# A change to a kernel

A Trainium2 kernel in Tile for eight cores. Each change is traced through the code before it is run; then its result is given, and at the end why.

## The inputs

From the reference program:

~~~python
D_MODEL = 1024
BATCH = 1
SEQ = 1024
DEPTH = 1
A_HEADS = 4
A_HEAD_DIM = 64
A_WIDTH = A_HEADS * A_HEAD_DIM
IDX_HEADS = 4
IDX_DIM = 64
TOPK_MAX = 256
B_GROUPS = 4
B_WIDTH = 256
B_GROUP_DIM = B_WIDTH // B_GROUPS
CHUNK = 128
C_HEADS = 4
C_HEAD_DIM = 32
C_V_DIM = 2 * C_HEAD_DIM
C_WIDTH = C_HEADS * C_V_DIM
N_BRANCH = 3
D_FF = 4 * D_MODEL
Q_BLOCK = 128
EPS = 1e-6
NEG = -1e30
IN_SIZES = (
    A_WIDTH, A_WIDTH, A_WIDTH,
    IDX_HEADS * IDX_DIM, IDX_DIM, IDX_HEADS,
    2 * B_WIDTH,
    C_HEADS * 2 * C_HEAD_DIM,
    C_HEADS * 2 * C_HEAD_DIM,
    C_WIDTH,
    N_BRANCH * D_MODEL,
)
N_IN = sum(IN_SIZES)
kernel_name = "hybrid_dsa_gmlp_diffattn_gated"
_first_inputs = setup_float32
_narrow_inputs = setup_float32
~~~

The reference program's inputs, by name, type and shape, before any split over the cores:

~~~text
x: bfloat16 [1, 1024, 1024]
attn_norm_g: bfloat16 [1, 1024]
w_in: bfloat16 [1, 1024, 5444]
idx_k_norm_g: bfloat16 [1, 64]
idx_k_norm_b: bfloat16 [1, 64]
sgu_norm_g: bfloat16 [1, 256]
sgu_norm_b: bfloat16 [1, 256]
sgu_w_s: bfloat16 [1, 4, 128, 128]
sgu_b_s: bfloat16 [1, 4, 128]
diff_lambda: bfloat16 [1, 4, 32]
diff_subln_g: bfloat16 [1, 64]
w_branch_a: bfloat16 [1, 256, 1024]
w_branch_b: bfloat16 [1, 256, 1024]
w_branch_c: bfloat16 [1, 256, 1024]
w_out: bfloat16 [1, 1024, 1024]
mlp_norm_g: bfloat16 [1, 1024]
w_ff1: bfloat16 [1, 1024, 4096]
w_ff2: bfloat16 [1, 4096, 1024]
final_norm_g: bfloat16 [1024]
~~~

## The kernel

This version passes the check below.

~~~python
import math
import numpy as np
import ml_dtypes
import concourse.bass as bass
import concourse.tile as tile
from concourse import mybir
from concourse.libnrt import PhysicalAddress, get_dma_mask_from_physical, logical_to_physical_core_id
from concourse.masks import make_identity
F32 = mybir.dt.float32
F16 = mybir.dt.float16
BF = mybir.dt.bfloat16
I16 = mybir.dt.int16
AF = mybir.ActivationFunctionType
OP = mybir.AluOpType
AX = mybir.AxisListType
ALL = [list(range(8))]
EPS = 1e-6
NEGV = -(2.0 ** 100)
UT, UK = 2.0 ** 60, 2.0 ** 80
def input_shard_spec():
    return {
        "x": (None, ("core_a", "core_b", "hbm"), None),
        "w_ff1": (None, None, "hbm"),
        "w_ff2": (None, None, "hbm"),
        "final_norm_g": ("hbm",),
    }
def kernel(tc, ins, outs):
    nc = tc.nc
    V, A, G, PE, SY = nc.vector, nc.scalar, nc.gpsimd, nc.tensor, nc.sync
    pos = np.arange(1024)
    cap_t = np.where(pos[None, :] <= pos[:, None], 16256.0, -16256.0)
    cap_d = nc.inline_tensor(cap_t.astype(ml_dtypes.bfloat16), name="cap_tbl")
    p = np.arange(128)
    tri_t = np.concatenate([np.where(p[None, :] <= p[:, None], 0.0, NEGV), np.where(p[None, :] >= p[:, None], 0.0, NEGV)], axis=1)
    tri_d = nc.inline_tensor(tri_t.astype(ml_dtypes.bfloat16), name="tri_tbl")
    from contextlib import ExitStack
    es = ExitStack()
    cp = es.enter_context(tc.tile_pool(name="cp", bufs=1))
    wp = es.enter_context(tc.tile_pool(name="wp", bufs=12))
    sp = es.enter_context(tc.tile_pool(name="sp", bufs=3))
    st = es.enter_context(tc.tile_pool(name="st", bufs=4))
    ps = es.enter_context(tc.psum_pool(name="ps", bufs=2))
    def after(ld, target):
        tc.add_manual_dep(ld.ins, target.ins.name, mybir.DependencyInfo(mybir.DependencyClass.Sync, mybir.DependencyReason.DATA), reason="order of loads")
    w_in = ins["w_in"][0]
    loads = []
    def ld(dst, src):
        i = SY.dma_start(out=dst, in_=src)
        loads.append(i)
        return i
    def throttle(n):
        if len(loads) > n:
            after(loads[-1], loads[-1 - n])
    def wt():
        return wp.tile([128, 8, 512], BF, name="w", tag="w")
    def wcols(t, o, a, b):
        return ld(t[:, :, o:o + b - a], w_in[:, a:b].rearrange("(k p) n -> p k n", p=128))
    xt = cp.tile([128, 1024], BF, name="xt")
    ld(xt[:], ins["x"][0])
    g12 = cp.tile([16, 128], BF, name="g12")
    ld(g12[0:8, :], ins["attn_norm_g"][0].rearrange("(k p) -> k p", p=128))
    ld(g12[8:16, :], ins["mlp_norm_g"][0].rearrange("(k p) -> k p", p=128))
    w_idx = wt()
    wcols(w_idx, 0, 768, 1092)
    w_qk = wt()
    wcols(w_qk, 0, 1604, 2116)
    kgb = cp.tile([128, 2], BF, name="kgb")
    for i in range(2):
        ld(kgb[64 * i:64 * i + 64, 0:1], ins["idx_k_norm_g"].rearrange("a d -> d a"))
        ld(kgb[64 * i:64 * i + 64, 1:2], ins["idx_k_norm_b"].rearrange("a d -> d a"))
    w_cv = wt()
    wcols(w_cv, 0, 2116, 2372)
    pid = SY.partition_id()
    tri = cp.tile([128, 2, 128], BF, name="tri")
    ld(tri[:], tri_d[:].rearrange("p (a b) -> p a b", a=2))
    wsg = cp.tile([128, 4, 128], BF, name="wsg")
    ld(wsg[:], ins["sgu_w_s"][0].rearrange("g t s -> t g s"))
    cap = sp.tile([128, 1024], BF, name="cap", tag="capeqn", bufs=1)
    ika = cp.tile([128, 8, 128], F16, name="ika")
    cr = cp.tile([128, 8, 128], F16, name="cr")
    yr = cp.tile([128, 8, 64], F16, name="yr")
    kva = sp.tile([128, 8, 520], F16, name="kva", tag="kva", bufs=1)
    hTa = [wp.tile([128, 8, 4, 128], F16, name="w", tag="w") for _ in range(2)]
    gs = wp.tile([128, 8, 3, 128], F16, name="w", tag="w")
    gt = cp.tile([128, 8, 384], F16, name="gt")
    gtb = gt[:].rearrange("p r (c t) -> p (r c) t", c=3)
    es.enter_context(tc.manual_schedule(engines={mybir.EngineType.PE, mybir.EngineType.Activation, mybir.EngineType.DVE, mybir.EngineType.Pool, mybir.EngineType.SP}))
    ecc = ExitStack()
    cc = ecc.enter_context(tc.collective(replica_groups=ALL, shared_outs=[ika[:], cr[:], yr[:], kva[:], hTa[0][:], hTa[1][:], gt[:]], sems=7))
    warm = cp.tile([128, 512], BF, name="warm")
    V.memset(warm[:], 0.5)
    kqT = cp.tile([128, 2, 8, 128], F16, name="kqT")
    qT = cp.tile([128, 4, 128], F16, name="qT")
    mpad = cp.tile([128, 8, 34], F16, name="mpad")
    G.memset(mpad[:], 0.0)
    G.memset(gs[:, 0, 0, 0:2], 0.0)
    wa0 = st.tile([128, 1], F32, name="wa0")
    A.activation(wa0[:], warm[:, 0:1], AF.Square)
    mhalf = cp.tile([128, 4], F32, name="mhalf")
    G.memset(mhalf[:], -0.5)
    idb = cp.tile([128, 128], BF, name="idb")
    make_identity(nc, idb[:])
    idf = cp.tile([128, 128], F16, name="idf")
    make_identity(nc, idf[:])
    ones = cp.tile([128, 1024], BF, name="ones")
    vaug = cp.tile([128, 8, 65], F16, name="vaug")
    kvm = cp.tile([128, 520], F16, name="kvm")
    def warmup(n, tag="O"):
        pw = ps.tile([128, 512], F32, name="pw", tag=tag)
        for _ in range(n):
            PE.matmul(pw[:], warm[:, 0:128], warm[:], start=True, stop=True)
    warmup(6)
    def rstd_of(ss, n, mul):
        m = st.tile([128, n], F32, name="rs_m", tag=f"rs_m{n}")
        V.tensor_scalar(m[:], ss, mul, EPS, OP.mult, OP.add)
        r = st.tile([128, n], F32, name="rs_r", tag=f"rs_r{n}")
        G.tensor_tensor(r[:], m[:], mhalf[:, 0:n], OP.pow)
        return r
    def rstd_two(s):
        m = st.tile([128, 1], F32, name="rs_m", tag="rs_m1")
        V.tensor_scalar(m[:], s[:, 0:1], s[:, 1:2], EPS, OP.add, OP.add)
        r = st.tile([128, 1], F32, name="rs_r", tag="rs_r1")
        G.tensor_tensor(r[:], m[:], mhalf[:, 0:1], OP.pow)
        return r
    def transpose4(src, ident, dt):
        t = ps.tile([128, 4, 128], dt, name="tp", tag="T")
        for k in range(4):
            PE.transpose(t[:, k, :], src[:, k * 128:(k + 1) * 128], ident[:])
        return t
    def bcast(ap, shape):
        return ap.to_broadcast(shape)
    j1 = sp.tile([128, 1024], BF, name="j1", tag="junk", bufs=1)
    s1 = st.tile([128, 2], F32, name="s1")
    A.activation(j1[:, 0:512], xt[:, 0:512], AF.Square, scale=1.0 / 32, accum_out=s1[:, 0:1])
    V.scalar_tensor_tensor(j1[:, 512:1024], xt[:, 512:1024], 1.0 / 1024, xt[:, 512:1024], OP.mult, OP.mult, accum_out=s1[:, 1:2])
    r1 = rstd_two(s1)
    tg = ps.tile([128, 16], BF, name="tg", tag="T")
    PE.transpose(tg[:], g12[:], idb[0:16, 0:16])
    gT = cp.tile([128, 16], F32, name="gT")
    A.copy(gT[:], tg[:])
    warmup(3)
    xh = sp.tile([128, 1024], F16, name="xh", tag="junk", bufs=1)
    V.tensor_scalar(xh[:], xt[:], r1[:], None, OP.mult)
    hT = cp.tile([128, 8, 128], F16, name="hT")
    th = [ps.tile([128, 5, 128], F16, name="th", tag="T") for _ in range(2)]
    for k in (5, 6, 7):
        PE.transpose(th[1][:, k - 5, :], xh[:, k * 128:(k + 1) * 128], idf[:])
    for k in range(5):
        PE.transpose(th[0][:, k, :], xh[:, k * 128:(k + 1) * 128], idf[:])
    for k in (5, 6, 7):
        A.activation(hT[:, k, :], th[1][:, k - 5, :], AF.Copy, scale=gT[:, k:k + 1])
    for a, b in ((0, 3), (3, 5)):
        V.tensor_tensor(hT[:, a:b, :], th[0][:, a:b, :], bcast(gT[:, a:b].unsqueeze(2), [128, b - a, 128]), OP.mult)
    pik = ps.tile([128, 512], F32, name="pik", tag="O")
    for k in range(8):
        PE.matmul(pik[:, 0:68], hT[:, k, :], w_idx[:, k, 256:324], start=(k == 0), stop=(k == 7))
    bst = st.tile([128, 6], F32, name="bst")
    V.bn_stats(bst[:], pik[:, 0:64])
    mv = st.tile([128, 2], F32, name="mv")
    V.bn_aggr(mv[:], bst[:])
    rk = rstd_of(mv[:, 1:2], 1, 1.0)
    piq = ps.tile([128, 512], F32, name="piq", tag="O")
    for c in range(2):
        for k in range(8):
            PE.matmul(piq[:, c * 128:c * 128 + 128], w_idx[:, k, c * 128:c * 128 + 128], hT[:, k, :], start=(k == 0), stop=(k == 7))
    qiT = cp.tile([128, 2, 128], F16, name="qiT")
    A.activation(qiT[:].rearrange("p c t -> p (c t)"), piq[:, 0:256], AF.Copy, scale=2.0 ** -6)
    kn = sp.tile([128, 2, 64], F16, name="kn", bufs=1)
    i_kn = V.tensor_scalar(kn[:], bcast(pik[:, 0:64].unsqueeze(1), [128, 2, 64]), mv[:, 0:1], rk[:], OP.subtract, OP.mult)
    tk = ps.tile([128, 128], F16, name="tk", tag="T")
    PE.transpose(tk[:], kn[:].rearrange("p a d -> p (a d)"), idf[:])
    pc = ps.tile([128, 512], F32, name="pc", tag="O")
    for k in range(8):
        PE.matmul(pc[:], hT[:, k, :], w_qk[:, k, :], start=(k == 0), stop=(k == 7))
    ikm = cp.tile([128, 128], F16, name="ikm")
    i_ikm = V.tensor_scalar(ikm[:], tk[:], kgb[:, 0:1], kgb[:, 1:2], OP.mult, OP.add)
    inc = cc.remote_dma_broadcast_einops(ika[:], ikm[:], remote_sem=cc.sems[0], repeat="R p f -> S p R f")
    cc.wait_inc(cc.sems[0], inc, acquire=[ika[:]])
    G.memset(kqT[:], 0.0)
    G.memset(kqT[32:34, 1, :, :], 256.0)
    G.memset(qT[:], 0.0)
    wi = cp.tile([128, 4], F32, name="wi")
    V.tensor_copy(wi[:], pik[:, 64:68])
    wa_ = st.tile([128, 1], F32, name="wa_")
    V.tensor_reduce(wa_[:], wi[:], AX.X, OP.max, apply_absolute_value=True)
    V.tensor_scalar(wa_[:], wa_[:], 1e-30, None, OP.max)
    wr_ = st.tile([128, 1], F32, name="wr_")
    V.reciprocal(wr_[:], wa_[:])
    V.tensor_scalar(wi[:], wi[:], wr_[:], None, OP.mult)
    dw = cp.tile([128, 4, 128], F16, name="dw")
    for h in range(4):
        i_dw = V.tensor_scalar(dw[:, h, :], idf[:], wi[:, h:h + 1], None, OP.mult)
    am2_ = st.tile([128, 2], F32, name="am2_")
    def dots(dst, h, n):
        b0 = 64 * (h % 2)
        PE.matmul(dst, qiT[b0:b0 + 64, h // 2, :], ika[b0:b0 + 64, 4 * n:4 * n + 4, :].rearrange("p r t -> p (r t)"), start=True, stop=True)
    rl = [[sp.tile([128, 2, 512], F16, name="rl", bufs=4) for _ in range(2)] for _ in range(2)]
    def wsum(n):
        psc = ps.tile([128, 512], F32, name="psc", tag="O")
        for h in range(4):
            PE.matmul(psc[:], dw[:, h, :], rl[n][h // 2][:, h % 2, :], start=(h == 0), stop=(h == 3))
        return psc
    pd = [ps.tile([128, 2, 512], F32, name="pd", tag="S") for _ in range(2)]
    for hp in range(2):
        for j in range(2):
            dots(pd[hp][:, j, :], 2 * hp + j, 0)
    pdt = [ps.tile([128, 512], F32, name="pdt", tag="T") for _ in range(2)]
    for j in range(2):
        dots(pdt[j][:], j, 1)
    i_r = A.activation(rl[0][1][:], pd[1][:], AF.Relu)
    A.activation(rl[1][0][:, 0, :], pdt[0][:], AF.Relu)
    pcv = ps.tile([128, 512], F32, name="pcv", tag="O")
    for k in range(8):
        PE.matmul(pcv[:, 0:256], hT[:, k, :], w_cv[:, k, 0:256], start=(k == 0), stop=(k == 7))
    cs = cp.tile([128, 8, 128], F16, name="cs")
    V.tensor_copy(cs[:, :, 0:32], pc[:, 0:256].rearrange("p (m d) -> p m d", m=8))
    V.tensor_copy(cs[:, :, 32:64], pc[:, 256:512].rearrange("p (m d) -> p m d", m=8))
    for c in range(2):
        i_cs = A.copy(cs[:, c:8:2, 64:128], pcv[:, 0:256].rearrange("p (m d) -> p m d", m=4))
    inc = cc.remote_dma_broadcast_einops(cr[:], cs[:], remote_sem=cc.sems[1], rearrange="R P S F -> S P R F")
    cc.wait_inc(cc.sems[1], inc, acquire=[cr[:]])
    after(ld(cap[:], cap_d[bass.ds(pid * 128, 128), :]), i_ikm)
    w_gs = wt()
    after(ld(w_gs[:, :, 0:384], w_in[:, bass.ds(pid * 384 + 2372, 384)].rearrange("(k p) n -> p k n", p=128)), i_ikm)
    fgr = cp.tile([1, 512], BF, name="fgr")
    ld(fgr[:], ins["final_norm_g"][:].partition_broadcast(1))
    fg = cp.tile([128, 512], BF, name="fg")
    bs4 = cp.tile([4, 128], BF, name="bs4")
    ld(bs4[:], ins["sgu_b_s"][0])
    dl = cp.tile([128, 4, 32], BF, name="dl")
    ld(dl[:], ins["diff_lambda"][0].partition_broadcast(128))
    w_uv = wt()
    aq_ = ld(w_uv[:, 0:4, :], w_in[0:512, 1092:1604].rearrange("(k p) n -> p k n", p=128))
    ld(w_uv[:, 4:8, :], w_in[512:1024, 1092:1604].rearrange("(k p) n -> p k n", p=128))
    w_aq = wt()
    wcols(w_aq, 0, 0, 512)
    w_av = wt()
    wcols(w_av, 0, 512, 768)
    vgb = cp.tile([128, 2, 256], BF, name="vgb")
    ld(vgb[:, 0, :], ins["sgu_norm_g"][0].partition_broadcast(128))
    ld(vgb[:, 1, :], ins["sgu_norm_b"][0].partition_broadcast(128))
    slg = cp.tile([128, 1], BF, name="slg")
    for i in range(2):
        ld(slg[i * 64:(i + 1) * 64, :], ins["diff_subln_g"].rearrange("a d -> d a"))
    big = []
    def big_ld(dst, src, ahead=3):
        k = dst.shape[1] // 2
        for i in range(2):
            big.append(ld(dst[:, i * k:i * k + k], src[:, i * k:i * k + k]))
            if len(big) > ahead:
                after(big[-1], big[-1 - ahead])
    def ld_br(nm):
        t = wt()
        v = t[:, 0:4, :].rearrange("p (k n) c -> p k (n c)", k=2)
        big_ld(v, ins[nm][0].rearrange("(k p) n -> p k n", p=128))
        w_br.append(v)
    w_br = []
    ld_br("w_branch_b")
    ld_br("w_branch_c")
    ld_br("w_branch_a")
    w_o = []
    for i in range(2):
        t = wt()
        big_ld(t[:], ins["w_out"][0][:, 512 * i:512 * (i + 1)].rearrange("(k p) n -> p k n", p=128))
        w_o.append(t)
    w1, w2 = [], []
    for i in range(4):
        t = wt()
        big_ld(t[:], ins["w_ff1"][0][:, 512 * i:512 * (i + 1)].rearrange("(k p) n -> p k n", p=128), 2)
        w1.append(t)
    for i in range(4):
        t = wt()
        big_ld(t[:], ins["w_ff2"][0][1024 * i:1024 * (i + 1), :].rearrange("(k p) n -> p k n", p=128), 2)
        w2.append(t)
    V.tensor_scalar(rl[0][0][:], pd[0][:], 0.0, None, OP.max)
    pd3 = ps.tile([128, 2, 512], F32, name="pd", tag="S")
    for j in range(2):
        dots(pd3[:, j, :], 2 + j, 1)
    A.activation(rl[1][0][:, 1, :], pdt[1][:], AF.Relu)
    sc0 = wsum(0)
    V.tensor_scalar(rl[1][1][:], pd3[:], 0.0, None, OP.max)
    V.tensor_reduce(am2_[:, 0:1], sc0[:], AX.X, OP.max, apply_absolute_value=True)
    sc1 = wsum(1)
    V.tensor_reduce(am2_[:, 1:2], sc1[:], AX.X, OP.max, apply_absolute_value=True)
    tq = ps.tile([64, 8, 128], F16, name="tq", tag="T")
    for r in range(8):
        PE.transpose(tq[:, r, :], cr[:, r, 0:64], idf[:])
    warmup(4, "T")
    for a in range(0, 8, 4):
        for c in range(2):
            i_kq = A.copy(kqT[0:32, c, a:a + 4, :], tq[32 * c:32 * c + 32, a:a + 4, :])
            if not a and not c:
                after(aq_, i_kq)
    qcT, kcT = kqT[:, 0, :, :], kqT[:, 1, :, :]
    am = st.tile([128, 1], F32, name="am")
    V.tensor_scalar(am[:], am2_[:, 0:1], am2_[:, 1:2], 1e-30, OP.max, OP.max)
    V.tensor_scalar(am[:], am[:], 1.0 / 16000, None, OP.mult)
    ar = st.tile([128, 1], F32, name="ar")
    V.reciprocal(ar[:], am[:])
    key = cp.tile([128, 1024], I16, name="key")
    for n, sc in ((0, sc0), (1, sc1)):
        V.scalar_tensor_tensor(key[:, 512 * n:512 * n + 512], sc[:], ar[:], cap[:, 512 * n:512 * n + 512], OP.mult, OP.min)
    for i in range(2):
        inc = cc.remote_dma_broadcast_einops(hTa[i][:].rearrange("p r a b -> p r (a b)"), hT[:, 4 * i:4 * i + 4, :].rearrange("p a b -> p (a b)"), remote_sem=cc.sems[4 + i], repeat="R p f -> S p R f")
        cc.wait_inc(cc.sems[4 + i], inc, acquire=[hTa[i][:]])
    G.memset(vaug[:, :, 64:65], 1.0)
    G.memset(kvm[:, 256:520], 1.0)
    G.tensor_copy(vaug[:, :, 0:64], cr[:, :, 64:128])
    G.memset(ones[:], 1.0)
    mxc = cp.tile([128, 8], F32, name="mxc")
    Sx = {}
    def c_s(i):
        S = Sx[i] = ps.tile([128, 1024], F32, name="Sc", tag="S")
        for c in range(i // 4 + 1):
            hi = min(4 * c + 4, i + 1)
            diag = hi == i + 1
            PE.matmul(S[:, 512 * c:128 * hi], qcT[:, i, :], kcT[:, 4 * c:hi, :].rearrange("p a b -> p (a b)"), start=True, stop=not diag)
            if diag:
                PE.matmul(S[:, 128 * i:128 * i + 128], idb[:], tri[:, 0, :], start=False, stop=True)
    scs = {}
    def c_half(i):
        w = 128 * (i + 1)
        scs[i] = sp.tile([128, 1024], BF, name="scb", tag="rl", bufs=4)
        A.copy(scs[i][:, 0:w], Sx[i][:, 0:w])
    def c_max(i):
        w = 128 * (i + 1)
        V.tensor_scalar(scs[i][:, 0:w], scs[i][:, 0:w], 1.0, -3.0e38, OP.mult, OP.max, accum_out=mxc[:, i:i + 1])
    uv = sp.tile([128, 512], F32, name="uv", bufs=1)
    wsT = cp.tile([128, 4, 128], BF, name="wsT")
    bs = cp.tile([128, 4], F32, name="bs")
    pu_ = []
    def b0():
        pu_.append(ps.tile([128, 512], F32, name="puv", tag="O"))
        for k in range(4):
            PE.matmul(pu_[0][:], hT[:, k, :], w_uv[:, k, :], start=(k == 0), stop=False)
    def b1():
        puv = pu_[0]
        for k in range(4, 8):
            PE.matmul(puv[:], hT[:, k, :], w_uv[:, k, :], start=False, stop=(k == 7))
        tw = ps.tile([128, 5, 128], BF, name="tw", tag="T")
        for g in range(4):
            PE.transpose(tw[:, g, :], wsg[:, g, :], idb[:])
        PE.transpose(tw[:, 4, 0:4], bs4[:], idb[0:4, 0:4])
        ux = sp.tile([128, 512], F32, name="ux", tag="mg", bufs=2)
        A.copy(ux[:], puv[:])
        G.tensor_tensor(uv[:], ux[:], ux[:], OP.mult)
        G.tensor_scalar(uv[:], uv[:], 0.044715, 1.0, OP.mult, OP.add)
        G.tensor_tensor(uv[:], uv[:], ux[:], OP.mult)
        uvs.append(ux)
        A.copy(wsT[:], tw[:, 0:4, :])
        A.copy(bs[:], tw[:, 4, 0:4])
        G.affine_select(out=wsT[:], in_=wsT[:], compare_op=OP.is_ge, fill=0.0, base=0, pattern=[[0, 4], [1, 128]], channel_multiplier=-1)
    bst2 = st.tile([128, 6], F32, name="bst2")
    mv2 = st.tile([128, 2], F32, name="mv2")
    rv = st.tile([128, 1], F32, name="rv")
    vt = sp.tile([128, 256], F32, name="vt", bufs=1)
    vnb = sp.tile([128, 256], BF, name="vnb", bufs=1)
    yb = sp.tile([128, 256], BF, name="yb", bufs=1)
    def b3():
        G.tensor_scalar(rv[:], mv2[:, 1:2], EPS, None, OP.add)
        G.tensor_tensor(rv[:], rv[:], mhalf[:, 0:1], OP.pow)
        G.tensor_scalar(vt[:], uv[:, 256:512], mv2[:, 0:1], rv[:], OP.subtract, OP.mult)
        G.tensor_tensor(vt[:], vt[:], vgb[:, 0, :], OP.mult)
        G.tensor_tensor(vnb[:], vt[:], vgb[:, 1, :], OP.add)
    def b4():
        psg = ps.tile([128, 512], F32, name="psg", tag="O")
        for g in range(4):
            PE.matmul(psg[:, g * 64:g * 64 + 64], wsT[:, g, :], vnb[:, g * 64:g * 64 + 64], start=(g == 0), stop=(g == 3))
        for g in range(4):
            A.activation(vt[:, g * 64:g * 64 + 64], psg[:, g * 64:g * 64 + 64], AF.Identity, bias=bs[:, g:g + 1])
        G.tensor_tensor(yb[:], vt[:], uv[:, 0:256], OP.mult)
    uvs = []
    def gelu():
        A.activation(uv[:], uv[:], AF.Tanh, scale=math.sqrt(2 / math.pi))
        G.tensor_scalar(uv[:], uv[:], 1.0, 0.5, OP.add, OP.mult)
        G.tensor_tensor(uv[:], uv[:], uvs[0][:], OP.mult)
    def mnc0():
        V.tensor_scalar(mpad[:, :, 32:33], mxc[:].unsqueeze(2), -1.0 / 256, None, OP.mult)
    def mnc1():
        V.scalar_tensor_tensor(mpad[:, :, 33:34], mxc[:].unsqueeze(2), -1.0 / 256, mpad[:, :, 32:33], OP.mult, OP.subtract)
    def c_row():
        for a in range(0, 8, 4):
            tm = ps.tile([128, 4, 128], F32, name="tm", tag="T")
            for i in range(a, a + 4):
                PE.matmul(tm[0:34, i - a, :], mpad[:, i, :], idf[:], start=True, stop=True)
            A.copy(kqT[32:34, 0, a:a + 4, :], tm[32:34, :, :])
    ys = cp.tile([128, 8, 64], F16, name="ys")
    po_ = {}
    def c_st(i):
        S = ps.tile([128, 8, 128], F32, name="ScT", tag="S")
        for j in range(i + 1):
            PE.matmul(S[:, j, :], kqT[:, 1, j, :], kqT[:, 0, i, :], start=True, stop=(j != i))
        PE.matmul(S[:, i, :], idb[:], tri[:, 1, :], start=False, stop=True)
        pT = sp.tile([128, 8, 128], F16, name="pT", bufs=3)
        A.activation(pT[:, 0:i + 1, :], S[:, 0:i + 1, :], AF.Exp, scale=32 ** -0.5)
        return pT
    def c_pv(i, pT):
        if i % 4 == 0:
            po_[i // 4] = ps.tile([128, 4, 65], F32, name="poc", tag="T")
        for j in range(i + 1):
            PE.matmul(po_[i // 4][:, i % 4, :], pT[:, j, :], vaug[:, j, :], start=(j == 0), stop=(j == i))
    def c_norm(g):
        rc4 = st.tile([128, 4, 1], F32, name="rc4")
        V.reciprocal(rc4[:], po_[g][:, :, 64:65])
        V.tensor_tensor(ys[:, 4 * g:4 * g + 4, :], po_[g][:, :, 0:64], bcast(rc4[:], [128, 4, 64]), OP.mult)
    incs = {}
    def c_back():
        incs["y"] = cc.remote_dma_broadcast_einops(yr[:], ys[:], remote_sem=cc.sems[2], rearrange="R P S F -> S P R F")
    def c_back_wait():
        cc.wait_inc(cc.sems[2], incs["y"], acquire=[yr[:]])
    pk_ = []
    def a_k(cs_):
        if not pk_:
            pk_.append(ps.tile([128, 512], F32, name="pk", tag="O"))
        for c in cs_:
            for k in range(8):
                PE.matmul(pk_[0][:, c * 128:c * 128 + 128], w_aq[:, k, c * 128:c * 128 + 128], hT[:, k, :], start=(k == 0), stop=(k == 7))
    def a_v():
        pv = ps.tile([128, 512], F32, name="pv", tag="O")
        for k in range(8):
            PE.matmul(pv[:, 0:256], hT[:, k, :], w_av[:, k, 0:256], start=(k == 0), stop=(k == 7))
        A.copy(kvm[:, 0:256], pk_[0][:, 256:512])
        A.copy(kvm[:, 256:516].rearrange("p (h d) -> p h d", h=4)[:, :, 0:64], pv[:, 0:256].rearrange("p (h d) -> p h d", h=4))
        for b in range(2):
            A.copy(qT[64 * b:64 * b + 64, b:4:2, :], pk_[0][64 * b:64 * b + 64, 0:256].rearrange("p (c t) -> p c t", c=2))
        incs["a"] = cc.remote_dma_broadcast_einops(kva[:], kvm[:], remote_sem=cc.sems[3], repeat="R p f -> S p R f")
    nlam = cp.tile([128, 1], F32, name="nlam")
    slf = cp.tile([128, 1], F32, name="slf")
    le = st.tile([128, 2], F32, name="le")
    ls = st.tile([128, 2], F32, name="ls")
    lt_ = st.tile([128, 2, 32], F32, name="lt_", bufs=1)
    def lam0():
        V.tensor_tensor(lt_[:], dl[:, 0:4:2, :], dl[:, 1:4:2, :], OP.mult)
    def lam1():
        V.tensor_reduce(ls[:], lt_[:], AX.X, OP.add)
    def lam_exp():
        A.activation(le[:], ls[:], AF.Exp)
    def lam2():
        V.tensor_scalar(nlam[:], le[:, 1:2], le[:, 0:1], -0.2, OP.subtract, OP.add)
    yc = cp.tile([128, 4, 64], F32, name="yc")
    ycn = sp.tile([128, 4, 64], F16, name="ycn", bufs=1)
    ysq = sp.tile([128, 4, 64], F32, name="ysq", bufs=1)
    def yc1():
        G.tensor_scalar(slf[:], slg[:], 0.8, None, OP.mult)
        G.tensor_scalar(yc[:], yr[:, 1:8:2, :], nlam[:], None, OP.mult)
        G.tensor_tensor(yc[:], yc[:], yr[:, 0:8:2, :], OP.add)
        G.tensor_tensor(ysq[:], yc[:], yc[:], OP.mult)
    yss = st.tile([128, 4], F32, name="yss")
    def yc2():
        V.tensor_reduce(yss[:], ysq[:], AX.X, OP.add)
    def yc3():
        ry = st.tile([128, 4], F32, name="ry")
        G.tensor_scalar(ry[:], yss[:], 1.0 / 64, EPS, OP.mult, OP.add)
        G.tensor_tensor(ry[:], ry[:], mhalf[:], OP.pow)
        G.tensor_tensor(ycn[:], yc[:], bcast(ry[:].unsqueeze(2), [128, 4, 64]), OP.mult)
    pg_, gth_ = {}, {}
    def gate_mm(u, ks=range(8)):
        j, h = u // 2, 4 * (u % 2)
        if ks[0] == 0:
            pg_[u] = ps.tile([128, 512], F32, name="pg", tag="O")
        for k in ks:
            PE.matmul(pg_[u][:], w_gs[:, k, 128 * j:128 * j + 128], hTa[k // 4][:, h:h + 4, k % 4, :], start=(k == 0), stop=(k == 7))
    def gate_tanh(u):
        gth_[u] = sp.tile([128, 512], F16, name="gth", bufs=3)
        A.activation(gth_[u][:], pg_[u][:], AF.Tanh, scale=0.5)
    def gate_add(u, E=G):
        h = 4 * (u % 2)
        E.tensor_scalar(gs[:, h:h + 4, u // 2, :], gth_[u][:].rearrange("p (s t) -> p s t", s=4), 1.0, None, OP.add)
    def gate(u, ks=range(8)):
        gate_mm(u, ks)
        if ks[-1] == 7:
            gate_tanh(u)
            gate_add(u)
    def gates_back():
        incs["g"] = cc.remote_dma_broadcast_einops(gt[:], gs[:].rearrange("p s c t -> p s (c t)"), remote_sem=cc.sems[6], rearrange="R P S F -> S P R F")
        cc.wait_inc(cc.sems[6], incs["g"], acquire=[gt[:]])
    pbs_, mgs = {}, {}
    yT_ = {}
    def branch_t(j, tag):
        y, dt, idn = ((yb[:], BF, idb), (ycn[:].rearrange("p h d -> p (h d)"), F16, idf))[j]
        ty = ps.tile([128, 2, 128], dt, name="ty", tag=tag)
        for k in range(2):
            PE.transpose(ty[:, k, :], y[:, k * 128:k * 128 + 128], idn[:])
        yT = yT_[j] = sp.tile([128, 2, 128], dt, name=f"yT{j}", bufs=1)
        if j == 1:
            A.activation(yT[:], ty[:], AF.Copy, scale=slf[:])
        else:
            A.copy(yT[:], ty[:])
        pbs_[j] = sp.tile([128, 8, 128], F16, name="pbs", bufs=2)
    def branch_p(j, n, tag, yT):
        pb = ps.tile([128, 4, 128], F32, name="pb", tag=tag)
        for c in range(4):
            q = slice((4 * n + c) * 128, (4 * n + c) * 128 + 128)
            for k in range(2):
                PE.matmul(pb[:, c, :], w_br[j][:, k, q], yT[:, k, :], start=(k == 0), stop=(k == 1))
        return pb
    def branch_m(j, n, tag="O"):
        A.copy(pbs_[j][:, 4 * n:4 * n + 4, :], branch_p(j, n, tag, yT_[j])[:])
    def tmul(j, n, E=G):
        if j not in mgs:
            mgs[j] = sp.tile([128, 8, 128], F16, name="mg", tag="mg", bufs=2)
        a = slice(4 * n, 4 * n + 4)
        E.tensor_tensor(mgs[j][:, a, :], gtb[:, 8 * (j + 1) + 4 * n:8 * (j + 1) + 4 * n + 4, :], pbs_[j][:, a, :], OP.mult)
    def tsum(n, E=G):
        a = slice(4 * n, 4 * n + 4)
        E.tensor_tensor(mgs[0][:, a, :], mgs[0][:, a, :], mgs[1][:, a, :], OP.add)
    cand = cp.tile([128, 1], F32, name="cand")
    V.memset(cand[:], 0.0)
    cmp = sp.tile([128, 1024], BF, name="cmp", tag="junk", bufs=1)
    def bisect(b, f1=None, f2=None):
        cnt = st.tile([128, 1], F32, name="cnt")
        V.tensor_scalar(cmp[:], key[:], cand[:], 0.0, OP.is_ge, OP.add, accum_out=cnt[:])
        if f1 is not None:
            f1()
        d = st.tile([128, 1], F32, name="d")
        if b > 0:
            V.tensor_scalar(d[:], cnt[:], 255.5, 0.5, OP.is_ge, OP.subtract)
        else:
            V.tensor_scalar(d[:], cnt[:], 255.5, 1.0, OP.is_ge, OP.subtract)
        if f2 is not None:
            f2()
        if b > 0:
            V.scalar_tensor_tensor(cand[:], d[:], float(2 ** b), cand[:], OP.mult, OP.add)
        else:
            V.tensor_tensor(cand[:], d[:], cand[:], OP.add)
    pts = {}
    def cstep(i, fill=None):
        pts[i] = c_st(i)
        if fill is not None:
            fill()
        if i > 0:
            c_pv(i - 1, pts[i - 1])
    def cm(i):
        return lambda: c_max(i)
    def seq(*fs):
        def f():
            for g in fs:
                g()
        return f
    lo, hi = range(4), range(4, 8)
    lo, hi = range(4), range(4, 8)
    for i in range(2):
        c_s(i)
        c_half(i)
    bisect(14, cm(0), cm(1))
    for i in range(2, 4):
        c_s(i)
        c_half(i)
    gate_mm(0, lo)
    gate_mm(1, lo)
    bisect(13, cm(2), cm(3))
    for i in range(4, 6):
        c_s(i)
        c_half(i)
    gate_mm(0, hi)
    bisect(12, lam0, lam1)
    lam_exp()
    gate_tanh(0)
    for i in range(6, 8):
        c_s(i)
        c_half(i)
    b0()
    b1()
    gate_mm(1, hi)
    gate_tanh(1)
    bisect(11, cm(4), cm(5))
    bisect(10, cm(6), cm(7))
    bisect(9, mnc0, mnc1)
    c_row()
    bisect(8)
    bisect(7, lam2, None)
    cstep(0, lambda: gate_mm(2))
    gelu()
    gate_tanh(2)
    cstep(1, lambda: a_k((2, 3)))
    cstep(2, lambda: a_k((0, 1)))
    cstep(3, a_v)
    bisect(6)
    cstep(4)
    bisect(5)
    cstep(5)
    pfg = ps.tile([128, 512], F32, name="pfg", tag="O")
    PE.matmul(pfg[:], ones[0:1, 0:128], fgr[:], start=True, stop=True)
    bisect(4)
    cstep(6)
    bisect(3, lambda: V.bn_stats(bst2[:], uv[:, 256:512]), lambda: V.bn_aggr(mv2[:], bst2[:]))
    b3()
    for u in range(3):
        gate_add(u)
    cstep(7)
    gate_mm(3, lo)
    c_pv(7, pts[7])
    gate_mm(3, hi)
    bisect(2)
    bisect(1)
    bisect(0)
    cc.wait_inc(cc.sems[3], incs["a"], acquire=[kva[:]])
    V.tensor_scalar(cand[:], cand[:], -16100.0, None, OP.max)
    nbias = st.tile([128, 1], F32, name="nbias")
    V.tensor_scalar(nbias[:], cand[:], -1.0, -0.5, OP.mult, OP.add)
    eqn = sp.tile([128, 1024], BF, name="eqn", tag="capeqn", bufs=1)
    V.tensor_scalar(eqn[:], key[:], cand[:], -UT, OP.is_equal, OP.mult)
    cbig = st.tile([128, 1], F32, name="cbig")
    V.tensor_scalar(cbig[:], cand[:], -UK, None, OP.mult)
    sg = st.tile([128, 1], F32, name="sg")
    sgj = sp.tile([128, 1024], BF, name="sgj", tag="junk", bufs=1)
    A.activation(sgj[:], key[:], AF.Sign, bias=nbias[:], accum_out=sg[:])
    kd = sp.tile([128, 1024], BF, name="kd", tag="mg", bufs=2)
    A.activation(kd[:], key[:], AF.Identity, bias=cbig[:], scale=UK)
    A.copy(fg[:], pfg[:])
    gate_tanh(3)
    c_norm(0)
    cum = sp.tile([128, 1024], F32, name="cum", tag="sm", bufs=3)
    V.tensor_tensor_scan(cum[:], ones[:], eqn[:], 0.0, OP.mult, OP.add)
    needn = st.tile([128, 1], F32, name="needn")
    V.tensor_scalar(needn[:], sg[:], 0.5 * UT, 255.5 * UT, OP.mult, OP.add)
    c_norm(1)
    c_back()
    c_back_wait()
    ex = sp.tile([128, 1024], BF, name="ex", tag="mg", bufs=2)
    V.scalar_tensor_tensor(ex[:], cum[:], needn[:], kd[:], OP.subtract, OP.add)
    V.tensor_scalar(ex[:], ex[:], 0.0, None, OP.min)
    def a_s(h):
        ch = h // 2
        S = ps.tile([128, 1024], F32, name="Sa", tag="S")
        for n in range(2):
            PE.matmul(S[:, n * 512:n * 512 + 512], qT[:, h, :], kva[:, 4 * n:4 * n + 4, ch * 128:ch * 128 + 128], start=True, stop=True)
        return S
    Ss = [a_s(0), a_s(1)]
    gate_mm(4)
    b4()
    yc1()
    gate_add(3)
    sms = {}
    def a_max(h):
        sm = sms[h] = sp.tile([128, 1024], F32, name="sm", tag="sm", bufs=3)
        mn = sms[h, 0] = st.tile([128, 1], F32, name="mn")
        V.tensor_tensor_reduce(sm[:], Ss[h][:], ex[:], -0.125, 3.0e38, OP.add, OP.min, mn[:])
    def a_exp(h):
        pa = sp.tile([128, 1024], F16, name="pa", tag="rl", bufs=4)
        A.activation(pa[:], sms[h][:], AF.Exp, bias=sms[h, 0][:], scale=-1.0)
        pas.append(pa)
    def a_t(pa, engs):
        pT = sp.tile([128, 8, 128], F16, name="pT", bufs=3)
        for i in range(2):
            t = transpose4(pa[:, 512 * i:512 * i + 512], idf, F16)
            if engs[i] is A:
                A.copy(pT[:, 4 * i:4 * i + 4, :], t[:])
            else:
                V.tensor_copy(pT[:, 4 * i:4 * i + 4, :], t[:])
        return pT
    def a_pv(h, pT):
        for j in range(8):
            PE.matmul(oa[:, h, :], pT[:, j, :], kva[:, j, 256 + 65 * h:256 + 65 * h + 65], start=(j == 0), stop=(j == 7))
    pas = []
    a_max(0)
    gate_tanh(4)
    gate_add(4, V)
    gate_mm(5)
    a_exp(0)
    gate_tanh(5)
    Ss.append(a_s(2))
    a_max(1)
    gate_add(5, V)
    gates_back()
    yc2()
    yc3()
    a_exp(1)
    Ss.append(a_s(3))
    a_max(2)
    a_exp(2)
    branch_t(0, "T")
    oa = ps.tile([128, 4, 65], F32, name="oa", tag="O")
    pT0 = a_t(pas[0], (V, V))
    ecc.close()
    a_max(3)
    pb0_ = [branch_p(0, 0, "S", yT_[0]), branch_p(0, 1, "O", yT_[0])]
    pT1 = a_t(pas[1], (A, V))
    a_exp(3)
    a_pv(0, pT0)
    branch_t(1, "S")
    for n in range(2):
        A.copy(pbs_[0][:, 4 * n:4 * n + 4, :], pb0_[n][:])
    pT2 = a_t(pas[2], (V, V))
    a_pv(1, pT1)
    pT3 = a_t(pas[3], (V, V))
    branch_m(1, 0)
    branch_m(1, 1, "S")
    a_pv(2, pT2)
    a_pv(3, pT3)
    warmup(3, "T")
    tmul(0, 1)
    tmul(1, 1)
    tsum(1)
    tmul(0, 0, V)
    ra = st.tile([128, 4, 1], F32, name="ra")
    V.reciprocal(ra[:], oa[:, :, 64:65])
    ya = sp.tile([128, 4, 64], F16, name="ya", bufs=1)
    V.tensor_tensor(ya[:], oa[:, :, 0:64], bcast(ra[:], [128, 4, 64]), OP.mult)
    tmul(1, 0, V)
    ty = ps.tile([128, 2, 128], F16, name="ty", tag="T")
    for k in range(2):
        PE.transpose(ty[:, k, :], ya[:].rearrange("p h d -> p (h d)")[:, k * 128:k * 128 + 128], idf[:])
    warmup(1)
    yaT = sp.tile([128, 2, 128], F16, name="yaT", bufs=1)
    V.tensor_copy(yaT[:], ty[:])
    mT = sp.tile([128, 8, 128], BF, name="mT", tag="rl", bufs=4)
    mga = sp.tile([128, 8, 128], F16, name="mga", tag="rl", bufs=4)
    tsum(0, V)
    pbs2 = [branch_p(2, n, "T", yaT) for n in range(2)]
    for n in range(2):
        a = slice(4 * n, 4 * n + 4)
        V.tensor_tensor(mga[:, a, :], gtb[:, a, :], pbs2[n][:], OP.mult)
        V.tensor_tensor(mT[:, a, :], mga[:, a, :], mgs[0][:, a, :], OP.add)
    x1b = sp.tile([128, 1024], BF, name="x1b", tag="junk", bufs=1)
    h2T = sp.tile([128, 8, 128], BF, name="h2T", tag="rl", bufs=4)
    po = [ps.tile([128, 512], F32, name="po", tag="O") for _ in range(2)]
    def w_out(n, ks):
        for k in ks:
            PE.matmul(po[n][:], mT[:, k, :], w_o[n][:, k, :], start=(k == 0), stop=(k == 7))
    def x1_of(n):
        sl = slice(n * 512, n * 512 + 512)
        V.scalar_tensor_tensor(x1b[:, sl], po[n][:], 0.5, xt[:, sl], OP.mult, OP.add)
    def h2_of(n):
        t = [ps.tile([128, 2, 128], BF, name="tp", tag="T") for _ in range(2)]
        for k in (2, 3, 0, 1):
            PE.transpose(t[k // 2][:, k % 2, :], x1b[:, (4 * n + k) * 128:(4 * n + k + 1) * 128], idb[:])
        for k in range(2, 4):
            A.activation(h2T[:, 4 * n + k, :], t[1][:, k - 2, :], AF.Copy, scale=gT[:, 8 + 4 * n + k:9 + 4 * n + k])
        V.tensor_tensor(h2T[:, 4 * n:4 * n + 2, :], t[0][:], bcast(gT[:, 8 + 4 * n:10 + 4 * n].unsqueeze(2), [128, 2, 128]), OP.mult)
    aTg = [wt() for _ in range(2)]
    aTv = [t[:].rearrange("p (a b) c -> p a (b c)", a=2) for t in aTg]
    h2g = sp.tile([128, 8, 128], BF, name="h2g", tag="rl", bufs=4)
    xg = sp.tile([128, 2, 513], F32, name="xg", tag="sm", bufs=3)
    ecc = ExitStack()
    cc = ecc.enter_context(tc.collective(replica_groups=ALL, shared_outs=[t[:] for t in aTg] + [h2g[:], xg[:]], sems=6))
    def arms():
        for arm in tc.SwitchCoreId([mybir.EngineType.Pool], n=256):
            lg = arm.logical
            yield lg % 8, [int(logical_to_physical_core_id(lg - lg % 8 + r, arm.node_id_4, trn_type="TRN2")) for r in range(8)]
    def send(phys, me, moves, sem):
        m = 0xFFFF
        for to, _, _ in moves:
            m &= get_dma_mask_from_physical(phys[me], phys[to])
        pieces = []
        for to, dst, src in moves:
            pa = PhysicalAddress.from_phys(phys[to])
            pieces.append(([src], [bass.Dst(dst, rid=pa.rid, pnc=pa.pnc, write_sem=sem.sem)]))
        cc.remote_dma_fused([bass.RemoteDMATransfer(dma_engine_mask=m, pieces=pieces)])
    pf_ = {}
    def ff1(u, f, ks):
        if (u, f) not in pf_:
            pf_[u, f] = ps.tile([128, 4, 128], F32, name="pf", tag="S")
        pf = pf_[u, f]
        for k in ks:
            for j in range(4):
                rhs = h2g[:, k, :] if u else h2T[:, k, :]
                PE.matmul(pf[:, j, :], w1[f][:, k, j * 128:j * 128 + 128], rhs, start=(k == 0 and j == 0), stop=(k == 7 and j == 3))
    w_out(0, lo)
    w_out(0, hi)
    x1_of(0)
    w_out(1, lo)
    h2_of(0)
    w_out(1, hi)
    x1_of(1)
    ff1(0, 0, lo)
    h2_of(1)
    ff1(0, 1, lo)
    for me, phys in arms():
        for n in range(2):
            a = slice(4 * n, 4 * n + 4)
            send(phys, me, [(me ^ 1, h2g[:, a, :], h2T[:, a, :])], cc.sems[n])
    for n in range(2):
        cc.wait_inc(cc.sems[n], 16, acquire=[h2g[:, 4 * n:4 * n + 4, :]])
    ff1(0, 0, hi)
    ff1(0, 1, hi)
    aT = sp.tile([128, 2, 4, 520], BF, name="aT", tag="kva", bufs=1)
    s2 = st.tile([128, 2], F32, name="s2")
    rq = st.tile([128, 1], F32, name="rq")
    x1 = sp.tile([128, 2, 513], F32, name="x1", tag="sm", bufs=3)
    def norm2():
        j2 = sp.tile([128, 1024], BF, name="j2", tag="mg", bufs=2)
        for n in range(2):
            sl = slice(n * 512, n * 512 + 512)
            V.scalar_tensor_tensor(x1[:, n, 0:512], po[n][:], 0.5, xt[:, sl], OP.mult, OP.add)
            A.activation(j2[:, sl], x1[:, n, 0:512], AF.Square, scale=1.0 / 32, accum_out=s2[:, n:n + 1])
        ss2 = st.tile([128, 1], F32, name="ss2")
        V.tensor_scalar(ss2[:], s2[:, 0:1], s2[:, 1:2], EPS, OP.add, OP.add)
        V.reciprocal(rq[:], ss2[:])
        V.tensor_copy(x1[:, :, 512:513], bcast(rq[:].unsqueeze(2), [128, 2, 1]))
    for u in range(2):
        for f in range(4):
            if u or f > 1:
                ff1(u, f, range(8))
            rr = sp.tile([128, 4, 128], BF, name="rr", bufs=2)
            A.activation(rr[:], pf_[u, f][:], AF.Relu)
            V.tensor_tensor(aT[:, u, f, 0:512].rearrange("p (a b) -> p a b", a=4), rr[:], rr[:], OP.mult)
            if u == 0 and f == 1:
                norm2()
    wa1 = st.tile([128, 1], F32, name="wa1")
    A.activation(wa1[:], warm[:, 0:1], AF.Sqrt)
    for me, phys in arms():
        b, c = me - me % 2, me % 2
        for u in range(2):
            p = (c + u) % 2
            for f in range(4):
                send(phys, me, [(b + d, aTv[c][:, p, f * 512:f * 512 + 512], aT[:, u, f, 0:512]) for d in range(2)], cc.sems[5 if p else 3 + c])
            if u == 0:
                send(phys, me, [(b + d, xg[:, c, :], x1[:, d, :]) for d in range(2)], cc.sems[2])
    cc.wait_inc(cc.sems[2], 32, acquire=[xg[:]])
    for c in range(2):
        cc.wait_inc(cc.sems[3 + c], 64, acquire=[aTv[c][:, 0, :]])
    cc.wait_inc(cc.sems[5], 128, acquire=[aTv[c][:, 1, :] for c in range(2)])
    ecc.close()
    x2 = sp.tile([128, 2, 513], F32, name="x2", tag="sm", bufs=3)
    s3 = cp.tile([128, 2, 4], F32, name="s3")
    j3 = sp.tile([128, 512], BF, name="j3", tag="junk", bufs=1)
    ob = sp.tile([128, 2, 512], BF, name="ob", tag="mg", bufs=2)
    s8 = cp.tile([128, 2, 4, 2, 4], F32, name="s8")
    epsc = cp.tile([128, 1], F32, name="epsc")
    ogs = [wt(), wt()]
    G.memset(epsc[:], EPS)
    G.memset(s3[:], 0.0)
    G.memset(s8[:], 0.0)
    for o in ogs:
        G.memset(o[:].bitcast(F32), 0.0)
    ov = [o[:].rearrange("p (r h) c -> p r (h c)", r=4) for o in ogs]
    out_r = outs[0][0].rearrange("(r p) f -> p r f", p=128)
    ecc = ExitStack()
    cc = ecc.enter_context(tc.collective(replica_groups=ALL, shared_outs=[o[:] for o in ogs] + [s8[:]], sems=4, alternate_barrier_sems=True))
    cuts = (((0, 256), (256, 512)), ((0, 256), (256, 384), (384, 448), (448, 512)))
    def rows(p):
        pieces, pys = cuts[p], {}
        def mm(i, ks):
            a, b = pieces[i]
            if i not in pys:
                pys[i] = ps.tile([128, 512], F32, name="py", tag="O")
            for c in ks:
                for q in range(16):
                    PE.matmul(pys[i][:, 0:b - a], aTv[c][:, p, q * 128:q * 128 + 128], w2[2 * c + q // 8][:, q % 8, a:b], start=(c == 0 and q == 0), stop=(c == 1 and q == 15))
        if p == 0:
            mm(0, (0,))
            mm(1, (0,))
        for i, (a, b) in enumerate(pieces):
            mm(i, (0, 1) if p else (1,))
            py = pys[i]
            V.scalar_tensor_tensor(x2[:, p, a:b], py[:, 0:b - a], xg[:, p, 512:513], xg[:, p, a:b], OP.mult, OP.add)
            A.activation(j3[:, a:b], x2[:, p, a:b], AF.Square, scale=1.0 / 32, accum_out=s3[:, p, i:i + 1])
            V.tensor_tensor(ob[:, p, a:b], x2[:, p, a:b], fg[:, a:b], OP.mult)
        for me, phys in arms():
            g, c = me // 2, me % 2
            for a, b in pieces:
                send(phys, me, [(0, ov[p][:, g, 512 * c + a:512 * c + b], ob[:, p, a:b])], cc.sems[p])
            send(phys, me, [(0, s8[:, p, g, c, :], s3[:, p, :])], cc.sems[2 + p])
            if me == 0:
                inc = sum(bin(get_dma_mask_from_physical(k, phys[0])).count("1") for k in phys)
                cc.wait_inc(cc.sems[2 + p], inc, acquire=[s8[:, p]])
                cc.wait_inc(cc.sems[p], len(pieces) * inc, acquire=[ov[p]])
    def store(p):
        sr = st.tile([128, 4], F32, name="sr")
        V.tensor_reduce(sr[:], s8[:, p].rearrange("p g c i -> p g (c i)"), axis=AX.X, op=OP.add)
        m3 = st.tile([128, 4], F32, name="m3")
        A.activation(m3[:], sr[:], AF.Sqrt, bias=epsc[:])
        r3 = st.tile([128, 4], F32, name="r3")
        V.reciprocal(r3[:], m3[:])
        for g in range(4):
            if g == 2:
                A.activation(ov[p][:, g, :], ov[p][:, g, :], AF.Copy, scale=r3[:, g:g + 1])
            else:
                V.tensor_scalar(ov[p][:, g, :], ov[p][:, g, :], r3[:, g:g + 1], None, OP.mult)
            SY.dma_start(out=out_r[:, 2 * g + p, :], in_=ov[p][:, g, :])
    rows(0)
    store(0)
    rows(1)
    store(1)
    ecc.close()
    es.close()
~~~

## The check

Each version is built for the chip and then run in the instruction-level simulator with its race detector on. The run must end, and the outputs must be finite and agree with the reference within bounds. A version can fail by a data race, a semaphore race, a deadlock, NaN or inf, wrong values, a read of memory that it has not written, or a refusal by the build. The simulator fills memory that was never written with NaN and refuses most reads of bytes that still belong to an earlier tile. Tile gives a tile its slot at its first write; tiles of one tag take their slots in the order in which the code first writes them, while other ready work may be reordered; a deadlock over slots is found when the kernel is built.

## Change 1, to the kernel above

~~~diff
--- before.py
+++ after.py
@@ -368,6 +368,7 @@
             PE.matmul(psg[:, g * 64:g * 64 + 64], wsT[:, g, :], vnb[:, g * 64:g * 64 + 64], start=(g == 0), stop=(g == 3))
         for g in range(4):
             A.activation(vt[:, g * 64:g * 64 + 64], psg[:, g * 64:g * 64 + 64], AF.Identity, bias=bs[:, g:g + 1])
+    def b5():
         G.tensor_tensor(yb[:], vt[:], uv[:, 0:256], OP.mult)
     uvs = []
     def gelu():
@@ -475,18 +476,20 @@
         incs["g"] = cc.remote_dma_broadcast_einops(gt[:], gs[:].rearrange("p s c t -> p s (c t)"), remote_sem=cc.sems[6], rearrange="R P S F -> S P R F")
         cc.wait_inc(cc.sems[6], incs["g"], acquire=[gt[:]])
     pbs_, mgs = {}, {}
-    yT_ = {}
+    yT_, ty_ = {}, {}
     def branch_t(j, tag):
         y, dt, idn = ((yb[:], BF, idb), (ycn[:].rearrange("p h d -> p (h d)"), F16, idf))[j]
         ty = ps.tile([128, 2, 128], dt, name="ty", tag=tag)
         for k in range(2):
             PE.transpose(ty[:, k, :], y[:, k * 128:k * 128 + 128], idn[:])
         yT = yT_[j] = sp.tile([128, 2, 128], dt, name=f"yT{j}", bufs=1)
+        ty_[j] = ty
+        pbs_[j] = sp.tile([128, 8, 128], F16, name="pbs", bufs=2)
+    def branch_e(j):
         if j == 1:
-            A.activation(yT[:], ty[:], AF.Copy, scale=slf[:])
+            A.activation(yT_[j][:], ty_[j][:], AF.Copy, scale=slf[:])
         else:
-            A.copy(yT[:], ty[:])
-        pbs_[j] = sp.tile([128, 8, 128], F16, name="pbs", bufs=2)
+            A.copy(yT_[j][:], ty_[j][:])
     def branch_p(j, n, tag, yT):
         pb = ps.tile([128, 4, 128], F32, name="pb", tag=tag)
         for c in range(4):
@@ -571,6 +574,7 @@
     bisect(7, lam2, None)
     cstep(0, lambda: gate_mm(2))
     gelu()
+    gate_add(0)
     gate_tanh(2)
     cstep(1, lambda: a_k((2, 3)))
     cstep(2, lambda: a_k((0, 1)))
@@ -579,14 +583,12 @@
     cstep(4)
     bisect(5)
     cstep(5)
-    pfg = ps.tile([128, 512], F32, name="pfg", tag="O")
-    PE.matmul(pfg[:], ones[0:1, 0:128], fgr[:], start=True, stop=True)
     bisect(4)
     cstep(6)
     bisect(3, lambda: V.bn_stats(bst2[:], uv[:, 256:512]), lambda: V.bn_aggr(mv2[:], bst2[:]))
     b3()
-    for u in range(3):
-        gate_add(u)
+    gate_add(1)
+    gate_add(2)
     cstep(7)
     gate_mm(3, lo)
     c_pv(7, pts[7])
@@ -607,7 +609,7 @@
     A.activation(sgj[:], key[:], AF.Sign, bias=nbias[:], accum_out=sg[:])
     kd = sp.tile([128, 1024], BF, name="kd", tag="mg", bufs=2)
     A.activation(kd[:], key[:], AF.Identity, bias=cbig[:], scale=UK)
-    A.copy(fg[:], pfg[:])
+    b4()
     gate_tanh(3)
     c_norm(0)
     cum = sp.tile([128, 1024], F32, name="cum", tag="sm", bufs=3)
@@ -617,6 +619,7 @@
     c_norm(1)
     c_back()
     c_back_wait()
+    b5()
     ex = sp.tile([128, 1024], BF, name="ex", tag="mg", bufs=2)
     V.scalar_tensor_tensor(ex[:], cum[:], needn[:], kd[:], OP.subtract, OP.add)
     V.tensor_scalar(ex[:], ex[:], 0.0, None, OP.min)
@@ -628,9 +631,8 @@
         return S
     Ss = [a_s(0), a_s(1)]
     gate_mm(4)
-    b4()
+    branch_t(0, "T")
     yc1()
-    gate_add(3)
     sms = {}
     def a_max(h):
         sm = sms[h] = sp.tile([128, 1024], F32, name="sm", tag="sm", bufs=3)
@@ -654,31 +656,34 @@
             PE.matmul(oa[:, h, :], pT[:, j, :], kva[:, j, 256 + 65 * h:256 + 65 * h + 65], start=(j == 0), stop=(j == 7))
     pas = []
     a_max(0)
+    a_max(1)
     gate_tanh(4)
+    a_exp(0)
+    branch_e(0)
+    Ss.append(a_s(2))
+    gate_mm(5, lo)
+    a_exp(1)
+    gate_add(3, V)
+    a_max(2)
+    Ss.append(a_s(3))
+    pT0 = a_t(pas[0], (V, V))
+    gate_mm(5, hi)
+    yc2()
+    yc3()
     gate_add(4, V)
-    gate_mm(5)
-    a_exp(0)
+    a_exp(2)
+    a_max(3)
     gate_tanh(5)
-    Ss.append(a_s(2))
-    a_max(1)
     gate_add(5, V)
     gates_back()
-    yc2()
-    yc3()
-    a_exp(1)
-    Ss.append(a_s(3))
-    a_max(2)
-    a_exp(2)
-    branch_t(0, "T")
-    oa = ps.tile([128, 4, 65], F32, name="oa", tag="O")
-    pT0 = a_t(pas[0], (V, V))
     ecc.close()
-    a_max(3)
     pb0_ = [branch_p(0, 0, "S", yT_[0]), branch_p(0, 1, "O", yT_[0])]
     pT1 = a_t(pas[1], (A, V))
     a_exp(3)
+    oa = ps.tile([128, 4, 65], F32, name="oa", tag="O")
     a_pv(0, pT0)
     branch_t(1, "S")
+    branch_e(1)
     for n in range(2):
         A.copy(pbs_[0][:, 4 * n:4 * n + 4, :], pb0_[n][:])
     pT2 = a_t(pas[2], (V, V))
@@ -688,7 +693,10 @@
     branch_m(1, 1, "S")
     a_pv(2, pT2)
     a_pv(3, pT3)
-    warmup(3, "T")
+    pfg = ps.tile([128, 512], F32, name="pfg", tag="T")
+    PE.matmul(pfg[:], ones[0:1, 0:128], fgr[:], start=True, stop=True)
+    A.copy(fg[:], pfg[:])
+    warmup(2, "T")
     tmul(0, 1)
     tmul(1, 1)
     tsum(1)
~~~

### Trace

**Step 1, the hunks.**
1. `b4` loses its last line, which becomes `b5` (Pool; `yb`, `vt`, `uv`).
2. `branch_t` keeps the transposes and records `ty_[j]`; the Activation evacuation becomes `branch_e(j)`.
3. `gate_add(0)` moves up behind `gelu()`.
4. `pfg` and its matmul leave tag "O"; `gate_add(1)` and `gate_add(2)` stay after `b3()`.
5. `A.copy(fg[:], pfg[:])` gives way to `b4()`.
6. `b5()` comes after `c_back_wait()`.
7. After `gate_mm(4)`, `branch_t(0, "T")` replaces `b4()`; `gate_add(3)` leaves Pool.
8. The attention section is reordered: `a_max`, `a_exp`, `a_s`, `a_t`, gates 3 to 5, `yc2`/`yc3`, `ecc.close()`, `oa`.
9. `branch_e(1)` follows `branch_t(1, "S")`.
10. `pfg` returns in tag "T" before `warmup(2, "T")`.

**Step 2, does split b4/b5 still produce yb in time?** `tc.manual_schedule` names PE, Activation, DVE, Pool and SP, so each engine's printed order matters for cycles. Pool runs `b3()`, `gate_add(1)`, `gate_add(2)`, then later `b5`. PE reaches the `psg` matmuls after `gate_mm(3, hi)`; they read `wsT` (from `b1`) and `vnb` (from `b3`). Activation, after `kd`, writes `vt` from `psg`; the earlier `vt` readers are Pool's in `b3`, which precede `vnb` and so precede `psg`. `b5` reads all 256 columns of `vt` and `uv[:, 0:256]` after `gelu`. `branch_t(0)` follows in the code and reads the finished `yb`. Its operands are SBUF only, so Pool may execute it. This closes at `b5()` standing ahead of `branch_t(0, "T")`.

**Step 3, tag "O", two one-bank slots.** First writes now run: pg0, pg1, puv, pg2, pk, pv, pg3, psg, pg4, pg5, `pb0_[1]`, oa, the `branch_m(1, 0)` tile, and so on.
- pg3 and psg take the slots of pk and pv, both emptied by the copies in `a_v`.
- pg4 needs pg3 or psg back. Activation runs the four `psg` activations and then `gate_tanh(3)`, neither of which needs pg4.
- pg5 needs the other slot, which the same two events free.
- `pb0_[1]` needs pg4, freed by `gate_tanh(4)`; oa needs pg5, freed by `gate_tanh(5)`.
- `branch_m(1, 0)` needs `pb0_[1]`, freed by the `pbs_[0]` copies, which Activation reaches earlier.

Moving the `oa` tile call changes nothing about its slot, since its first write was and is `a_pv(0, pT0)`. No cycle exists in this tag.

**Step 4, tag "T".** po_[0], po_[1], ty0, tp, tp for `pas[0]`. ty0 takes the slot that `c_norm(0)` frees; the first tp takes the one `c_norm(1)` frees; the second tp waits for ty0, hence for `branch_e(0)`. Activation order is `gate_tanh(4)`, `a_exp(0)`, `branch_e(0)`, `a_exp(1)`. `branch_e(0)` needs only the `ty` transposes, which PE issues before `a_s(2)`. The transposes of `pas[0]` need `a_exp(0)`, ahead of `branch_e(0)` on Activation, so PE's wait resolves.
Later, pfg follows the tiles of `a_t(pas[3])`, which DVE copies empty. `warmup(2, "T")` takes the other slot and needs no reader. The `ty` tile of `ya` then takes a free one. No stall remains.

**Step 5, tag "S", two slots of two banks.** `a_s(0)` and `a_s(1)` fill both. `a_s(2)` waits on `a_max(0)`, `a_s(3)` on `a_max(1)`; DVE now does both first, with only `a_s(0)`, `a_s(1)` and `ex` as inputs. `pb0_[0]` waits on `a_max(2)`, and `branch_t(1, "S")` on `a_max(3)`. Could DVE be stuck before `a_max(3)`? Its queue there is: `gate_add(3, V)`, `a_max(2)`, two pT0 copies, `yc2`, `gate_add(4, V)`, `a_max(3)`. The copies need PE's `a_t`, issued after `a_s(3)`. `yc2` needs Pool's `yc1`, issued after `b5`. `gate_add(4)` needs `gate_tanh(4)`. Each producer lies in front of anything needing `a_max(3)`.

**Step 6, gth with three slots.** Tiles 0, 1, 2 fill them. `gate_tanh(3)` needs gth0, freed by the early `gate_add(0)`. `gate_tanh(4)` needs gth1 and `gate_tanh(5)` gth2, freed by Pool's `gate_add(1)` and `gate_add(2)` ahead of the `kva` wait. Thus `gate_add(3, V)` after `gate_tanh(4)` in the text costs no slot. The early `gate_add(0)` writes `gs[:, 0:4, 0, :]`, whose slot was already opened by the `G.memset(gs[:, 0, 0, 0:2], 0.0)`.

**Step 7, are all six gates written before the send?** u=0,1,2 on Pool; u=3,4,5 on DVE: h alternates 0 and 4, j runs 0, 0, 1, 1, 2, 2. u=3 writes `gs[:, 4:8, 1, :]`. All six calls precede `gates_back()` and cover 8×3×128. The source is one tracked tile. `gate_mm(5, lo)` and `(5, hi)` run k=0..7 in one bank with `a_s(3)` and the transposes between them in other tags' banks. The Trainium skill clears has_written per bank and quadrant only, so the partial sum survives.

**Step 8, SBUF rotation in the attention.** "sm", three slots: cum, sm0, sm1; sm2 takes cum's after `ex`; sm3 takes sm0's after `a_exp(0)`. `mn` has four buffers for four heads. "rl": pa0..pa3 take scb slots whose `c_max` readers finished during the bisection. "mg": ux, kd; ex takes ux's slot after `gelu`. "pT": pT3 needs `a_pv(0)`, which PE issues before `a_t(pas[3])`. Nothing here closes on itself.

**Step 9, cross-core and close.** `c_back_wait` precedes `b5` and `yc1`. Pool's `yc3` needs `yc2`, and `gates_back` needs `gate_add(5, V)`, behind `gate_tanh(5)`. That needs PE's `gate_mm(5, hi)` after `a_t(pas[0])`; none needs Pool after `yc1`. A peer's sends rest on the same chain. Both semaphores keep one send and one wait. `ecc.close()` still follows the last wait; its internals are not printed.

**Step 10, fg and branch_e names.** `fg` is first read in `rows`, long after its new copy. `ones` and `fgr` have no later writer. `branch_e(1)` reads `slf`, written at the head of `yc1`. `yT_[0]` is written by `branch_e(0)` before `branch_p(0, 0, ...)`; `pbs_[0]` exists before its copies. `pfg` is read by Activation from PSUM, which the Trainium skill allows.

**Step 11, forecast.** No fault was found. The riskiest new access is the `pas[0]` transpose into the bank that ty0 held, with evacuation now apart from `branch_t`; it closes at `branch_e(0)` standing directly after `a_exp(0)` on Activation. The version should pass, with residual doubt over the unprinted close of the collective.

Verdict before the run: it passes the check (chance of passing: 87 in 100).

### Result

The version passed the check.

## Why change 1 passed

A near version deadlocked:

~~~text
concourse.bass_interp.DeadlockException: Deadlock detected!
Tile w_359 (needed by I-360, InstDMACopy from kernel.py::48) is waiting for a slot of tag 'w' (without tag= or offset=, a tile's tag is its name) of pool 'wp' (bufs=12); all of that tag's slots are held by w_136, w_137, w_138, w_313, w_335, w_338, w_341, w_344, w_347, w_350, w_353, w_356.
Tile psg_840 (needed by I-841, InstMatmult from kernel.py::368) is waiting for a slot of tag 'O' of pool 'ps' (bufs=2); all of that tag's slots are held by pfg_738, pg_795.
If the tiles on a line above must be live at the same time, raise bufs= for their tag or give some of them another tag.
[cut]
~~~

From that version to this one:

~~~diff
--- before.py
+++ after.py
@@ -584,6 +584,4 @@
     bisect(5)
     cstep(5)
-    pfg = ps.tile([128, 512], F32, name="pfg", tag="O")
-    PE.matmul(pfg[:], ones[0:1, 0:128], fgr[:], start=True, stop=True)
     bisect(4)
     cstep(6)
@@ -614,5 +612,4 @@
     b4()
     gate_tanh(3)
-    A.copy(fg[:], pfg[:])
     c_norm(0)
     cum = sp.tile([128, 1024], F32, name="cum", tag="sm", bufs=3)
@@ -697,5 +694,8 @@
     a_pv(2, pT2)
     a_pv(3, pT3)
-    warmup(3, "T")
+    pfg = ps.tile([128, 512], F32, name="pfg", tag="T")
+    PE.matmul(pfg[:], ones[0:1, 0:128], fgr[:], start=True, stop=True)
+    A.copy(fg[:], pfg[:])
+    warmup(2, "T")
     tmul(0, 1)
     tmul(1, 1)
~~~

The easiest break is tag "O", which has two slots (`bufs=2`). `b4()` now precedes `gate_tanh(3)` on Activation, so `psg` must get its slot without needing any later Activation instruction.

In the near version the first writes ran `pk`, `pv`, `pfg`, `pg` of gate 3, `psg`. The matmul into `pfg` stood after `cstep(5)`, and `A.copy(fg[:], pfg[:])` after `b4()` and `gate_tanh(3)`. The message says `psg_840` waits while `pfg_738` and `pg_795` hold both slots. Their readers are that copy and `gate_tanh(3)`, both queued behind the four `psg` activations. That closes the cycle. The `w_359` line is likely a consequence.

Here `pfg` is written late, in tag "T". Gate 3 and `psg` take the slots of `pk` and `pv`, which the copies in `a_v` empty before `b4()`. In tag "T", `A.copy(fg[:], pfg[:])` comes directly after its matmul. In the passing kernel the `pfg` copy and `gate_tanh(3)` came before `b4()`.

The deciding rule, from the code and the message: a tile's slot returns only after its readers, and a manually scheduled Activation queue keeps the printed order. The deadlock was found while building, so nothing reached a chip.

The trace in hindsight. The forecast was right. Step 3 decided it: "pg3 and psg take the slots of pk and pv, both emptied by the copies in `a_v`", with the Activation reads of `psg` and of gate 3 needing no `pg4`. It did not spell out that an early `pfg` in "O" would close the cycle.

Step 1 is false in "9. `branch_e(1)` follows": that edit lies in the eighth of nine printed hunks, not a hunk of its own. Step 4 is too narrow in "the second tp waits for ty0": a slot freed by the first `tp`, through its DVE copy, would serve as well, and neither route closes a cycle.

Step 9 left the internals of `ecc.close()` open as unprinted. The run settles that doubt for the simulator.

To carry over. When a PSUM reader is moved along an in-order Activation queue, list the first writes of its tag and check that the tiles holding its slots are not freed only by reads queued behind it.
